# A change to a kernel

A Trainium2 kernel in raw Bass. Each change is traced through the code before it is run; then its result is given, and at the end why.

## The inputs

From the reference program:

~~~python
D_MODEL = 1024
BATCH = 1
SEQ = 512
DEPTH = 2
CHUNK = 64
Q_BLOCK = 128
D_FF = 2816
EPS = 1e-6
ROPE_BASE = 10000.0
ROPE_DIM = 32
MLA_HEADS = 8
MLA_Q_RANK = 256
MLA_KV_RANK = 128
MLA_NOPE = 64
MLA_ROPE = ROPE_DIM
MLA_V = 64
GLA_HEADS = 4
GLA_DK = 32
GLA_DV = 64
GLA_GATE_RANK = 16
GLA_TAU = 16.0
RET_HEADS = 4
RET_DK = ROPE_DIM
RET_DV = 64
MLA_WIDTH = MLA_HEADS * MLA_V
GLA_WIDTH = GLA_HEADS * GLA_DV
RET_WIDTH = RET_HEADS * RET_DV
MIX_WIDTH = MLA_WIDTH + GLA_WIDTH + RET_WIDTH
IN_SPLITS = (
    MLA_Q_RANK, MLA_KV_RANK, MLA_ROPE,
    GLA_HEADS * GLA_DK, GLA_HEADS * GLA_DK, GLA_WIDTH,
    GLA_GATE_RANK, GLA_WIDTH,
    RET_HEADS * RET_DK, RET_HEADS * RET_DK, RET_WIDTH,
    RET_WIDTH,
)
D_IN = sum(IN_SPLITS)
kernel_name = "hybrid_mla_gla_retention_macaron"
_drawn_inputs = setup_inputs
def setup_inputs(seed: int = 0) -> dict:
    key = jax.random.key(seed)
    ks = jax.random.split(key, 24)
    f32 = jnp.float32
    nrm = lambda k, shape, fan_in: jax.random.normal(k, shape, f32) * (fan_in ** -0.5)
    gain = lambda k, n: 1.0 + 0.02 * jax.random.normal(k, (DEPTH, n), f32)
    x = jax.random.normal(ks[0], (BATCH, SEQ, D_MODEL), f32)
    offset = jax.random.randint(ks[1], (BATCH, 1), 0, SEQ, dtype=jnp.int32)
    positions = offset + jnp.arange(SEQ, dtype=jnp.int32)[None, :]
    return {
        "x": x,
        "positions": positions,
        "ffn1_pre_g": gain(ks[2], D_MODEL),
        "ffn1_post_g": gain(ks[3], D_MODEL),
        "ffn1_w_gate": nrm(ks[4], (DEPTH, D_MODEL, D_FF), D_MODEL),
        "ffn1_w_up": nrm(ks[5], (DEPTH, D_MODEL, D_FF), D_MODEL),
        "ffn1_w_down": nrm(ks[6], (DEPTH, D_FF, D_MODEL), D_FF),
        "mix_pre_g": gain(ks[7], D_MODEL),
        "mix_post_g": gain(ks[8], D_MODEL),
        "w_in": nrm(ks[9], (DEPTH, D_MODEL, D_IN), D_MODEL),
        "mla_q_norm_g": gain(ks[10], MLA_Q_RANK),
        "mla_w_q_up": nrm(ks[11], (DEPTH, MLA_Q_RANK, MLA_HEADS * (MLA_NOPE + MLA_ROPE)), MLA_Q_RANK),
        "mla_kv_norm_g": gain(ks[12], MLA_KV_RANK),
        "mla_w_kv_up": nrm(ks[13], (DEPTH, MLA_KV_RANK, MLA_HEADS * (MLA_NOPE + MLA_V)), MLA_KV_RANK),
        "gla_w_gate_up": nrm(ks[14], (DEPTH, GLA_GATE_RANK, GLA_HEADS * GLA_DK), GLA_GATE_RANK),
        "gla_b_gate": 0.1 * jax.random.normal(ks[15], (DEPTH, GLA_HEADS * GLA_DK), f32),
        "gla_norm_g": gain(ks[16], GLA_DV),
        "ret_norm_g": gain(ks[17], RET_DV),
        "w_out": nrm(ks[18], (DEPTH, MIX_WIDTH, D_MODEL), MIX_WIDTH),
        "ffn2_pre_g": gain(ks[19], D_MODEL),
        "ffn2_post_g": gain(ks[20], D_MODEL),
        "ffn2_w_gate": nrm(ks[21], (DEPTH, D_MODEL, D_FF), D_MODEL),
        "ffn2_w_up": nrm(ks[22], (DEPTH, D_MODEL, D_FF), D_MODEL),
        "ffn2_w_down": nrm(ks[23], (DEPTH, D_FF, D_MODEL), D_FF),
    }
def setup_inputs(seed=0):
    import zlib
    import numpy as np
    out = dict(_drawn_inputs(seed))
    spreads = {}
    factors = {'mla_q_norm_g': 8.0,
     'mla_kv_norm_g': 7.035,
     'gla_norm_g': 14.664,
     'ret_norm_g': 15.744,
     'ffn2_pre_g': 3.818,
     'ffn2_post_g': 5.538}
    for name, (base, spread) in spreads.items():
        noise = np.random.default_rng([zlib.crc32(name.encode()), seed]).standard_normal(out[name].shape)
        drawn = base * np.exp(spread * noise) if base else spread * noise
        out[name] = __import__('jax').numpy.asarray(drawn.astype(out[name].dtype))
    for name, factor in factors.items():
        out[name] = (out[name] * factor).astype(out[name].dtype)
    return out
~~~

## The kernel

This version passes the check below. Parts that the changes do not touch are left out, as marked.

~~~python
from contextlib import ExitStack
import concourse.bass as bass
from concourse import mybir
ALU = mybir.AluOpType
ACT = mybir.ActivationFunctionType
F32 = mybir.dt.float32
F32R = mybir.dt.float32r
I32 = mybir.dt.int32
AX_X = mybir.AxisListType.X
P = 128
SEQ = 512
D = 1024
DT = D // P
DEPTH = 2
FF = 2816
FT = FF // P
CHUNK = 64
NCHUNK = SEQ // CHUNK
BLK = SEQ // P
EPS = 1e-6
TAU = 16.0
HEADS = 8
NOPE, ROPE, DV = 64, 32, 64
# ... lines 24 to 26 left out
GV = GH * DV
GATE_RANK = 16
MASKED = -3.0e38
FFN_PAIRS = FT + FT // 2
IN_PAIRS, OUT_PAIRS = 8, 4
# ... lines 32 to 37 stand in the diff
G_Q, G_KV, G_GLA, G_RET = 48, 50, 51, 52
GAINS = 53
C_ID = 0
# ... lines 41 to 44 left out
C_QDEC = C_LOW + CHUNK
C_KDEC = C_QDEC + CHUNK
C_CDEC = C_KDEC + CHUNK
# ... lines 48 to 61 stand in the diff
    with ctx:
        def sb(name, shape, dt=F32, stack=ctx):
            return stack.enter_context(nc.sbuf_tensor(name, shape, dt))
        per_layer, ahead = {}, {}
        def sem(name, times, before=0):
            made = ctx.enter_context(nc.semaphore(name))
            per_layer[made], ahead[made] = times, before
            return made
        def counter(layer):
            def due(semaphore, n):
                return layer * per_layer[semaphore] + n + ahead[semaphore]
            return due
        ps = ctx.enter_context(nc.psum_tensor("ps", [P, 8, 512], F32))
        x = sb("x", [P, DT, SEQ])
        xH = sb("xH", [P, DT, SEQ], F32R)
        xL = sb("xL", [P, DT, SEQ], F32R)
        raw = sb("raw", [P, 2, 2 * SLAB])
# ... lines 79 to 86 stand in the diff
        sq = sb("sq", [P, 2, SEQ])
        acc = sb("acc", [P, SEQ])
        ident = sb("ident", [P, P])
        ones = sb("ones", [P, 1])
        ones_row = sb("ones_row", [P, P])
        gains_all = sb("gains_all", [P, DEPTH, GAINS])
        gains = sb("gains", [P, GAINS])
        mean = sb("mean", [P, 32])
# ... lines 95 to 101 left out
        share = sb("share", [P, 2])
        with ExitStack() as hidden:
            hH = sb("hH", [P, FT, SEQ], F32R, hidden)
            hL = sb("hL", [P, FT, SEQ], F32R, hidden)
        mq = sb("mq", [P, 2, SEQ])
        ckv = sb("ckv", [P, SEQ])
        krgg = sb("krgg", [P, SEQ])
        gq = sb("gq", [P, SEQ])
        gk = sb("gk", [P, SEQ])
        rq = sb("rq", [P, SEQ])
# ... lines 112 to 118 stand in the diff
        wkv = sb("wkv", [P, HEADS * (NOPE + DV)])
        wgu = sb("wgu", [P, GH * DK])
        bias = sb("bias", [P, GH * DK])
        const = sb("const", [P, CONSTS])
        zg = sb("zg", [P, SEQ])
        eb = sb("eb", [P, SEQ])
        enb = sb("enb", [P, SEQ])
# ... lines 126 to 151 left out
        landed = [sem(f"pair_landed{i}", 16 * PAIRS // 2) for i in range(2)]
        wH_ready = sem("wH_ready", PAIRS)
# ... lines 154 to 173 stand in the diff
        hH_ready = sem("hH_ready", 2 * FT)
        hL_ready = sem("hL_ready", 2 * FT)
        dve_step = sem("dve_step", DVE_STEPS)
# ... lines 177 to 215 left out
        mixL_ready = sem("mixL_ready", 8)
# ... lines 217 to 230 left out
        turn_kept = sem("turn_kept", HEADS * BLK)
        head_done = sem("head_done", HEADS)
# ... lines 233 to 243 stand in the diff
                    sp.wait_ge(wL_ready, 2 * m + (slot - 1))
                    sp.dma_start(raw[:, slot, :], stream[2 * m + slot]).then_inc(landed[slot], 16)
            for n, k in enumerate(X_ORDER):
                sp.wait_ge(x_ready, ahead[x_ready] + DEPTH * per_layer[x_ready] - DT + n + 1)
                sp.dma_start(out[:, k, :], x[:, k, :]).then_inc(out_stored, 16)
            sp.wait_ge(out_stored, 16 * DT)
        @block.tensor
        def _(pe):
# ... lines 252 to 281 stand in the diff
                    for c in range(BLK):
                        last = mm(ps[:, bank, c * P:(c + 1) * P], rstd[:, c:c + 1].broadcast_to([P, P]), ident[:],
                                  start=True, stop=True)
                    last.then_inc(spread_ready, 1)
                def down_pair(p, slot, moving, first, last_pair):
                    pe.wait_ge(wH_ready, due(wH_ready, p + 1))
                    pe.wait_ge(wL_ready, due(wL_ready, p + 1))
                    for d in F_ORDER:
                        for j in range(2):
                            at = j * SLAB + d * P
                            h, l = moving[j]
                            last = three(ps[:, d, :], WH[:, slot, at:at + P], WL[:, slot, at:at + P], h, l,
                                         first and j == 0, last_pair and j == 1)
                        if last_pair and d != F_ORDER[-1]:
                            last.then_inc(f_ready, 1)
# ... lines 297 to 312 stand in the diff
                        pe.wait_ge(hL_ready, due(hL_ready, FT * f_stage + f + 2))
                        return [(hH[:, f + a, :], hL[:, f + a, :]) for a in range(2)]
                    for j in range(2):
                        down_pair(base + FT + j, (slot + j) % 2, hidden(j, 2 * j), j == 0, False)
                    with pe.Fori(1, FT // 4) as m:
                        for j in range(2):
                            down_pair(base + FT + 2 * m + j, (slot + j) % 2, hidden(j, 4 * m + 2 * j), False, False)
# ... lines 320 to 328 stand in the diff
                    def pair(i, banks, **kw):
                        tiles_pair(base + i, (slot + i) % 2, banks, **kw)
                    def values_pair(i, banks):
                        s = (slot + i) % 2
                        pe.wait_ge(wH_ready, due(wH_ready, base + i + 1))
                        pe.wait_ge(wL_ready, due(wL_ready, base + i + 1))
                        for b in range(BLK):
                            dst = ps[:, banks[b // 2], (b % 2) * GV:(b % 2 + 1) * GV]
                            for k in range(DT):
                                at, tok = k * GV, slice(b * P, (b + 1) * P)
                                mm(dst, xH[:, k, tok], WH[:, s, at:at + GV], start=k == 0, stop=False)
# ... lines 340 to 355 stand in the diff
                        last = mm(dst, ones_row[QK:QK + 1, :], bias[QK:QK + 1, :], start=False, stop=True)
                    last.then_inc(z_ready, 1)
                    values_pair(4, (2, 3))
                    pe.wait_ge(latent_sq, due(latent_sq, 3))
                    for c in range(BLK):
                        tok = slice(c * P, (c + 1) * P)
                        mm(ps[:, 6, c:c + 1], sq[:, 0, tok], ones[:], start=True, stop=False)
                        mm(ps[:, 6, c:c + 1], sq[:, 1, tok], ones[:], start=False, stop=True)
                        last = mm(ps[:, 6, 4 + c:5 + c], acc[:, tok], ones[:], start=True, stop=True)
                    last.then_inc(col_ready, 1)
# ... lines 366 to 374 left out
                    pe.wait_ge(rstd_ready, due(rstd_ready, norm + 2))
# ... lines 376 to 379 left out
                    last.then_inc(spread_ready, 1)
                    pair(7, (2, 3))
                    mm(ps[:, 5, :], rot, rq[:], start=True, stop=True).then_inc(rot_ready, 1)
                    pe.wait_ge(in_kept, due(in_kept, 10))
                    mm(ps[:, 0, :], rot, rk[:], start=True, stop=True).then_inc(rot_ready, 1)
                    mm(ps[0:QK, 1, :], rot[NOPE:QK, 0:QK], krgg[NOPE:QK, :], start=True, stop=True).then_inc(rot_ready, 1)
# ... lines 386 to 396 left out
                    for b in range(BLK):
                        banks = (4, 5) if b % 2 == 0 else (2, 3)
# ... lines 399 to 417 left out
                    def gr_values(b):
                        pe.wait_ge(gr_ready, due(gr_ready, b + 1))
                        for kind, (attn, state) in enumerate(((attn_g, s_gla), (attn_r, s_ret))):
                            for h in range(GH):
                                rows = slice(DV * (h % 2), DV * (h % 2 + 1))
                                bank = 2 * kind + h // 2
# ... lines 424 to 464 left out
                    def make_k(h):
# ... lines 466 to 469 left out
                        at = h * (NOPE + DV)
# ... lines 471 to 477 left out
                    for t in range(4):
                        for c in range(BLK):
                            for h in range(2):
                                at = t * 8 + 2 * c + h
# ... lines 482 to 534 left out
                    pe.wait_ge(mixL_ready, due(mixL_ready, 8))
# ... lines 536 to 544 left out
        def _(act):
            af = nc.scalar.activation
            steps = [0]
            with act.Fori(0, DEPTH) as layer:
                due = counter(layer)
                steps[0] = 0
                def link(instruction):
# ... lines 552 to 558 stand in the diff
                    af(WH[:, slot, :], raw[:, slot, :], ACT.Copy).then_inc(wH_ready, 1)
                def high_at(p):
                    high(p, p // 2, p % 2)
                def split_x(stage, p):
# ... lines 563 to 622 stand in the diff
                    act.dma_start(cos[:].bitcast(I32), positions.partition_broadcast(P)).then_inc(mix_landed, 16)
                    act.dma_start(wq[:, 0, :], w_q_up[layer, 0]).then_inc(mix_landed, 16)
                    act.dma_start(wq[:, 1, :], w_q_up[layer, 1]).then_inc(mix_landed, 16)
# ... lines 626 to 631 stand in the diff
                    af(sin[:], sin[:], ACT.Sin).then_inc(sine_ready, 1)
                    act.wait_ge(in_kept, due(in_kept, 3))
                    act.wait_ge(mean_ready, due(mean_ready, norm + 1))
                    for j in range(2):
                        af(sq[:, j, :], mq[:, j, :], ACT.Square).then_inc(latent_sq, 1)
                    af(acc[:], ckv[:], ACT.Square).then_inc(latent_sq, 1)
                    high_at(base + 4)
                    def keep_values(i):
                        banks = (2, 3) if i == 0 else (4, 5)
                        act.wait_ge(pair_done, due(pair_done, base + 5 + i))
                        for b in range(BLK):
                            last = af(v_tok[:, b, i * GV:(i + 1) * GV],
                                      ps[:, banks[b // 2], (b % 2) * GV:(b % 2 + 1) * GV], ACT.Copy,
                                      scale=rx_col[:, b:b + 1])
# ... lines 646 to 651 left out
                    af(kf[:], kf[:], ACT.Ln, bias=1.0).then_inc(soft_ready, 1)
# ... lines 653 to 655 left out
                    af(eb[:], ps[:, 7, :], ACT.Exp).then_inc(exp_ready, 1)
                    af(enb[:], ps[:, 7, :], ACT.Exp, scale=-1.0).then_inc(exp_ready, 1)
# ... lines 658 to 662 left out
                    for t in range(4):
                        act.wait_ge(in_kept, due(in_kept, 9 + t))
                        af(gates[t][:], gates[t][:], ACT.Silu).then_inc(gate_silu, 1)
# ... lines 666 to 668 left out
                    af(kt_gla[:].rearrange("p b f -> p (b f)"), ps[:, 6, :], ACT.Copy).then_inc(kt_kept, 1)
                    act.wait_ge(kt_psum, due(kt_psum, 2))
                    af(kt_ret[:].rearrange("p b f -> p (b f)"), ps[:, 7, :], ACT.Copy).then_inc(kt_kept, 1)
# ... lines 672 to 690 left out
                    def keep_q(h):
# ... lines 692 to 694 left out
                        af(qT[0:QK, h % 2, :], ps[0:QK, 0, :], ACT.Copy).then_inc(q_kept, 1)
                    def keep_k(h):
                        act.wait_ge(k_psum, due(k_psum, h + 1))
                        af(kT[0:NOPE, h % 2, :], ps[0:NOPE, 2, :], ACT.Copy).then_inc(k_kept, 1)
                    keep_q(0)
                    keep_k(0)
                    for t in range(4):
                        act.wait_ge(o_gated, due(o_gated, t + 1))
                        af(xH[:, 4 + t, :], o_tok[t][:], ACT.Copy).then_inc(mixH_ready, 1)
                    def exps(h, b):
                        n = h * BLK + b
                        width = (b + 1) * P
# ... lines 707 to 712 left out
                    def keep_turn(h, b):
# ... lines 714 to 717 left out
                        at = b * (b + 1) // 2 * P
                        af(probT[:, at:at + (b + 1) * P], ps[:, 5 + n % 2, 0:(b + 1) * P],
                           ACT.Copy).then_inc(turn_kept, 1)
                    for h in range(HEADS):
# ... lines 722 to 733 left out
                        if h % 2:
                            act.wait_ge(head_done, due(head_done, h + 1))
# ... lines 736 to 742 stand in the diff
        @block.vector
        def _(dve):
            tt, ts, stt = nc.vector.tensor_tensor, nc.vector.tensor_scalar, nc.vector.scalar_tensor_tensor
            steps = [0]
# ... lines 747 to 754 stand in the diff
                def link(instruction):
                    steps[0] += 1
                    instruction.then_inc(dve_step, 1)
                    dve.wait_ge(dve_step, due(dve_step, steps[0]))
                nc.vector.tensor_copy(gains[:], gains_all[:, bass.ds(layer, 1), :].rearrange("p a g -> p (a g)")).then_inc(gains_ready, 1)
                dve.wait_ge(gains_ready, due(gains_ready, 1))
                def lows(p, slot):
                    dve.wait_ge(wH_ready, due(wH_ready, p + 1))
# ... lines 763 to 779 stand in the diff
                    for j, dst in enumerate((gate, up)):
                        last = tt(dst[:], ps[:, banks[j], :], rstd_x[:], ALU.mult)
                    last.then_inc(gu_scaled, 1)
                    dve.wait_ge(silu_ready, due(silu_ready, n + 1))
# ... lines 784 to 850 stand in the diff
                    dve.wait_ge(mix_landed, due(mix_landed, 16 * 7))
                    link(nc.vector.tensor_copy(sin[:], cos[:].bitcast(I32)))
                    link(ts(sin[:], sin[:], inv_freq, None, ALU.mult))
                    link(ts(cos[:], sin[:], 1.0 / TWO_PI, ROUND, ALU.mult, ALU.add))
                    link(ts(cos[:], cos[:], ROUND, None, ALU.subtract))
                    for c in (C1, C2, C3):
                        link(stt(sin[:], cos[:], -c, sin[:], ALU.mult, ALU.add))
                    ts(sin[:], sin[:], 3.1415925, -3.1415925, ALU.min, ALU.max).then_inc(angle_ready, 1)
                    dve.wait_ge(pair_done, due(pair_done, base + 3))
# ... lines 860 to 864 left out
                    ts(cos[:], cos[:], -2.0, 1.0, ALU.mult, ALU.add).then_inc(rope_ready, 1)
                    dve.wait_ge(pair_done, due(pair_done, base + 4))
# ... lines 867 to 869 left out
                    dve.wait_ge(col_ready, due(col_ready, norm + 2))
                    ts(mean[:, 0:BLK], ps[:, 6, 0:BLK], 1.0 / QR, EPS, ALU.mult, ALU.add)
                    ts(mean[:, BLK:2 * BLK], ps[:, 6, BLK:2 * BLK], 1.0 / KVR, EPS, ALU.mult, ALU.add).then_inc(mean_ready, 1)
                    dve.wait_ge(z_ready, due(z_ready, 1))
                    dve.wait_ge(soft_ready, due(soft_ready, 1))
                    stt(zg[:], ps[:, 7, :], 0.0, kf[:], ALU.min, ALU.subtract).then_inc(log_ready, 1)
# ... lines 876 to 879 left out
                    dve.wait_ge(spread_ready, due(spread_ready, norm + 2))
                    for j in range(2):
                        stt(mq[:, j, :], mq[:, j, :], gains[:, G_Q + j:G_Q + j + 1], ps[:, 6, :], ALU.mult,
                            ALU.mult).then_inc(latent_ready, 1)
                    stt(ckv[:], ckv[:], gains[:, G_KV:G_KV + 1], ps[:, 4, :], ALU.mult, ALU.mult).then_inc(latent_ready, 1)
                    dve.wait_ge(exp_ready, due(exp_ready, 3))
                    tt(kf[:], gk[:], enb[:], ALU.mult).then_inc(k_ready, 1)
                    tt(kb[:], gk[:], eb[:], ALU.mult).then_inc(k_ready, 1)
                    tt(zg[:], zg[:], gk[:], ALU.mult).then_inc(k_ready, 1)
# ... lines 889 to 920 left out
                    for b in range(BLK):
                        banks = (4, 5) if b % 2 == 0 else (2, 3)
                        dve.wait_ge(ds_ready, due(ds_ready, b + 1))
                        for c in range(2 if b < BLK - 1 else 1):
# ... lines 925 to 929 left out
                            else:
                                at = n * CHUNK + CHUNK - 1
# ... lines 932 to 966 left out
                    dve.wait_ge(spread_ready, due(spread_ready, norm + 3))
                    dve.wait_ge(gate_silu, due(gate_silu, 4))
                    dve.wait_ge(o_kept, due(o_kept, 4))
                    for t in range(4):
                        g = G_GLA if t < 2 else G_RET
                        link(stt(o_tok[t][:], o_tok[t][:], gains[:, g:g + 1], ps[:, 4 + t, :], ALU.mult, ALU.mult))
                        tt(o_tok[t][:], o_tok[t][:], gates[t][:], ALU.mult).then_inc(o_gated, 1)
                    for t in range(4):
                        dve.wait_ge(mixH_ready, due(mixH_ready, t + 1))
                        tt(xL[:, 4 + t, :], o_tok[t][:], xH[:, 4 + t, :].bitcast(F32), ALU.subtract).then_inc(mixL_ready, 1)
                    def tops(h, b):
                        n = h * BLK + b
                        width = (b + 1) * P
# ... lines 980 to 983 left out
                        ts(minus_top[:, n % 2:n % 2 + 1], top[:, n % 2:n % 2 + 1], -(QK ** -0.5), None,
                           ALU.mult).then_inc(top_ready, 1)
                    def probs(h, b):
# ... lines 987 to 990 left out
                        ts(pr, pr, share[:, n % 2:n % 2 + 1], None, ALU.mult).then_inc(prob_ready, 1)
                    for h in range(HEADS):
# ... lines 993 to 1002 left out
                        if h % 2:
                            dve.wait_ge(mixH_ready, due(mixH_ready, 4 + h // 2 + 1))
                            tt(xL[:, h // 2, :], ps[:, 7, :], xH[:, h // 2, :].bitcast(F32),
# ... lines 1006 to 1022 stand in the diff
                def power(norm, width):
                    pool.wait_ge(mean_ready, due(mean_ready, norm + 1))
                    nc.gpsimd.tensor_tensor(rstd[:, 0:width], mean[:, 0:width], minus_half[:, 0:width],
                                            ALU.pow).then_inc(rstd_ready, 1)
                split_x(0)
                power(0, 4)
# ... lines 1029 to 1035 stand in the diff
                pool.wait_ge(cleared, due(cleared, 1))
                power(3, 8)
                def queries(b):
# ... lines 1039 to 1054 left out
                pool.sem_inc(pool_passed)
                for j in range(2):
                    if j:
                        pool.wait_ge(kpe_copied, due(kpe_copied, 1))
                        pool.sem_inc(pool_passed)
                    nc.gpsimd.tensor_copy(kT[NOPE:QK, j, :], krgg[NOPE:QK, :]).then_inc(kpe_copied, 1)
                pool.wait_ge(kpe_copied, due(kpe_copied, 2))
                pool.sem_inc(pool_passed)
# ... lines 1063 to 1066 left out
def pack(np, inputs):
# ... lines 1068 to 1072 left out
    for l in range(DEPTH):
# ... lines 1074 to 1081 left out
        at = np.cumsum([0, 256, 128, 32, 128, 128, 256, 16, 256, 128, 128, 256, 256])
        mq, mkv, mkr, gq, gk, gv, gg, gr, rq, rk, rv, rg = (int(a) for a in at[:-1])
# ... lines 1084 to 1142 left out
~~~

## The check

Each version is built for the chip and then run in the instruction-level simulator with its race detector on. The run must end, and the outputs must be finite and agree with the reference within bounds. A version can fail by a data race, a semaphore race, a deadlock, NaN or inf, wrong values, a read of memory that it has not written, or a refusal by the build. The simulator fills memory that was never written with NaN and refuses most reads of bytes that still belong to an earlier tile.

## Change 1, to the kernel above

~~~diff
--- before.py
+++ after.py
@@ -32,6 +32,7 @@
 MIX_PAIRS = IN_PAIRS + OUT_PAIRS
 PAIRS = 2 * FFN_PAIRS + MIX_PAIRS
 SLAB = 8 * P
+SQUARES = 2 * DT - 1
 NORMS = 8
 G_PRE = (0, 16, 32)
 G_POST = (8, 24, 40)
@@ -48,14 +49,14 @@
 C_HSEL = C_CDEC + 1
 C_INV = C_HSEL + 2
 CONSTS = C_INV + 1
-X_ORDER = [1, 0, 2, 3, 4, 5, 6, 7]
+X_ORDER = [0, 1, 2, 3, 4, 5, 6, 7]
 F_ORDER = [4, 5, 6, 7, 0, 1, 2, 3]
 TWO_PI = 6.283185307179586
 C1 = 6.28125
 C2 = 0.0019350051879882812
 C3 = TWO_PI - C1 - C2
 ROUND = 12582912.0
-DVE_STEPS = 158
+DVE_STEPS = 161
 ACT_STEPS = 2
 def hybrid_trunk(nc, x_in, positions, stream, gains_in, w_q_up, w_kv_up, w_gate_up, b_gate, consts, out):
     ctx = ExitStack()
@@ -79,8 +80,8 @@
         WH = sb("WH", [P, 2, 2 * SLAB], F32R)
         WL = sb("WL", [P, 2, 2 * SLAB], F32R)
         rstd_x = sb("rstd_x", [P, SEQ])
-        rstd_f = sb("rstd_f", [P, SEQ])
-        f0 = sb("f0", [P, SEQ])
+        f_last = sb("f_last", [P, SEQ])
+        gate3 = sb("gate3", [P, SEQ])
         gate = sb("gate", [P, SEQ])
         up = sb("up", [P, SEQ])
         xg = [gate, up]
@@ -112,7 +113,7 @@
         rk = sb("rk", [P, SEQ])
         o_tok = [gq, gk, rq, rk]
         v_tok = sb("v_tok", [P, BLK, 2 * GV])
-        gates = [gate, up, f0, rstd_f]
+        gates = [gate, up, f_last, gate3]
         cos = sb("cos", [P, SEQ])
         sin = sb("sin", [P, SEQ])
         wq = sb("wq", [P, 2, HEADS * QK])
@@ -154,20 +155,22 @@
         wL_ready = sem("wL_ready", PAIRS)
         pair_done = sem("pair_done", PAIRS, 2)
         start_landed = sem("start_landed", 0)
+        x_landed = [sem(f"x_landed{i}", 0) for i in range(4)]
         start_ready = sem("start_ready", 0)
         x_ready = sem("x_ready", 3 * DT, DT)
         gains_ready = sem("gains_ready", 1)
         xH_ready = sem("xH_ready", 3 * DT)
-        xL_ready = sem("xL_ready", 3 * DT)
+        xL0_ready = sem("xL0_ready", 3)
+        xL_ready = sem("xL_ready", 3 * (DT - 1))
         sq_ready = sem("sq_ready", 6 * DT)
-        sq_used = sem("sq_used", 6 * DT)
-        f0_ready = sem("f0_ready", 3)
+        sq_used = sem("sq_used", 3 * SQUARES)
+        f_last_kept = sem("f_last_kept", 3)
         f_ready = sem("f_ready", 3 * (DT - 1))
         col_ready = sem("col_ready", NORMS)
         mean_ready = sem("mean_ready", NORMS)
         rstd_ready = sem("rstd_ready", NORMS)
         spread_ready = sem("spread_ready", NORMS)
-        spread_kept = sem("spread_kept", 6)
+        spread_kept = sem("spread_kept", 3)
         gu_scaled = sem("gu_scaled", 2 * FT)
         silu_ready = sem("silu_ready", 2 * FT)
         h_ready = sem("h_ready", 2 * FT)
@@ -233,11 +236,15 @@
         block = ctx.enter_context(nc.Block())
         @block.sync
         def _(sp):
-            sp.dma_start(x[:], x_in).then_inc(start_landed, 16)
+            sp.dma_start(gains_all[:], gains_in.rearrange("l p g -> p l g")).then_inc(start_landed, 16)
+            sp.dma_start(raw[:, 0, :], stream[0]).then_inc(landed[0], 16)
+            for c in range(4):
+                sp.dma_start(x[:, 2 * c:2 * c + 2, :], x_in[:, 2 * c:2 * c + 2, :]).then_inc(x_landed[c], 16)
+            sp.dma_start(raw[:, 1, :], stream[1]).then_inc(landed[1], 16)
             sp.dma_start(ident[:], consts[:, C_ID:C_ID + P]).then_inc(start_landed, 16)
-            sp.dma_start(gains_all[:], gains_in.rearrange("l p g -> p l g")).then_inc(start_landed, 16)
-            for slot in range(2):
-                sp.dma_start(raw[:, slot, :], stream[slot]).then_inc(landed[slot], 16)
+            for c in range(4):
+                sp.wait_ge(x_landed[c], 16)
+                sp.sem_inc(x_ready, 2)
             with sp.Fori(1, DEPTH * PAIRS // 2) as m:
                 for slot in range(2):
                     sp.wait_ge(wH_ready, 2 * m + (slot - 1))
@@ -252,30 +259,47 @@
             mm = nc.tensor.matmul
             pe.sem_inc(pair_done, 2)
             pe.wait_ge(start_ready, 1)
-            pe.wait_ge(start_landed, 48)
+            pe.wait_ge(start_landed, 32)
             def three(dst, wh, wl, xh, xl, start, stop):
                 mm(dst, wh, xh, start=start, stop=False)
                 mm(dst, wh, xl, start=False, stop=False)
                 return mm(dst, wl, xh, start=False, stop=stop)
             with pe.Fori(0, DEPTH) as layer:
                 due = counter(layer)
-                def tiles_pair(p, slot, banks, widths=(P, P), split=None):
+                def first_pair(p, slot, banks, stage):
                     pe.wait_ge(wH_ready, due(wH_ready, p + 1))
                     pe.wait_ge(wL_ready, due(wL_ready, p + 1))
                     for n, k in enumerate(X_ORDER):
-                        if split is not None:
-                            pe.wait_ge(xH_ready, due(xH_ready, split + n + 1))
-                            pe.wait_ge(xL_ready, due(xL_ready, split + n + 1))
+                        pe.wait_ge(xH_ready, due(xH_ready, DT * stage + n + 1))
+                        for j in range(2):
+                            at = j * SLAB + k * P
+                            mm(ps[:, banks[j], :], WH[:, slot, at:at + P], xH[:, k, :], start=n == 0, stop=False)
+                            mm(ps[:, banks[j], :], WL[:, slot, at:at + P], xH[:, k, :], start=False, stop=False)
+                        if n == 0:
+                            pe.wait_ge(xL0_ready, due(xL0_ready, stage + 1))
+                        else:
+                            pe.wait_ge(xL_ready, due(xL_ready, (DT - 1) * stage + n))
+                        for j in range(2):
+                            at = j * SLAB + k * P
+                            last = mm(ps[:, banks[j], :], WH[:, slot, at:at + P], xL[:, k, :],
+                                      start=False, stop=n == DT - 1)
+                    last.then_inc(pair_done, 1)
+                def tiles_pair(p, slot, banks, widths=(P, P), spread_norm=None):
+                    pe.wait_ge(wH_ready, due(wH_ready, p + 1))
+                    pe.wait_ge(wL_ready, due(wL_ready, p + 1))
+                    for n, k in enumerate(X_ORDER):
+                        if n == DT // 2 and spread_norm is not None:
+                            spread(spread_norm, 6)
                         for j in range(2):
                             at = j * SLAB + k * P
                             last = three(ps[0:widths[j], banks[j], :], WH[:, slot, at:at + widths[j]],
                                          WL[:, slot, at:at + widths[j]], xH[:, k, :], xL[:, k, :],
                                          n == 0, n == DT - 1)
                     last.then_inc(pair_done, 1)
-                def columns(src, bank, squares):
+                def columns(bank, squares):
                     pe.wait_ge(sq_used, due(sq_used, squares))
                     for c in range(BLK):
-                        last = mm(ps[:, bank, c:c + 1], src[:, c * P:(c + 1) * P], ones[:], start=True, stop=True)
+                        last = mm(ps[:, bank, c:c + 1], acc[:, c * P:(c + 1) * P], ones[:], start=True, stop=True)
                     last.then_inc(col_ready, 1)
                 def spread(norm, bank):
                     pe.wait_ge(rstd_ready, due(rstd_ready, norm + 1))
@@ -297,16 +321,17 @@
                     last.then_inc(pair_done, 1)
                 def ffn(stage, f_stage, base, norm):
                     slot = base % 2
-                    for i in range(2):
-                        tiles_pair(base + i, (slot + i) % 2, (2 * i, 2 * i + 1),
-                                   split=DT * stage if i == 0 else None)
-                    columns(acc, 4, 2 * DT * stage + DT)
-                    spread(norm, 5)
-                    with pe.Fori(1, FT // 2) as i:
+                    first_pair(base, slot, (0, 7), stage)
+                    tiles_pair(base + 1, 1 - slot, (2, 3))
+                    columns(6, SQUARES * stage + DT)
+                    tiles_pair(base + 2, slot, (4, 5), spread_norm=norm)
+                    with pe.Fori(1, FT // 2 - 1) as i:
                         for j in range(2):
-                            pe.wait_ge(gu_scaled, due(gu_scaled, FT * f_stage + 2 * i + j - 1))
-                            tiles_pair(base + 2 * i + j, (slot + j) % 2, (2 * j, 2 * j + 1))
-                    pe.wait_ge(spread_kept, due(spread_kept, 2 * stage + 1))
+                            pe.wait_ge(gu_scaled, due(gu_scaled, FT * f_stage + 2 * i + j))
+                            tiles_pair(base + 2 * i + 1 + j, (slot + 1 + j) % 2, (2 * j, 2 * j + 1))
+                    pe.wait_ge(gu_scaled, due(gu_scaled, FT * (f_stage + 1) - 2))
+                    tiles_pair(base + FT - 1, 1 - slot, (0, 1))
+                    pe.wait_ge(spread_kept, due(spread_kept, stage + 1))
                     pe.wait_ge(gu_scaled, due(gu_scaled, FT * (f_stage + 1)))
                     def hidden(j, f):
                         pe.wait_ge(hH_ready, due(hH_ready, FT * f_stage + f + 2))
@@ -320,9 +345,17 @@
                     down_pair(base + FT + FT // 2 - 1, slot, hidden(0, FT - 2), False, True)
                     after(stage, norm + 1)
                 def after(stage, norm):
-                    pe.wait_ge(f0_ready, due(f0_ready, stage + 1))
-                    columns(acc, 0, 2 * DT * (stage + 1))
-                    spread(norm, 0)
+                    pe.wait_ge(f_last_kept, due(f_last_kept, stage + 1))
+                    pe.wait_ge(sq_used, due(sq_used, SQUARES * (stage + 1)))
+                    for c in range(BLK):
+                        mm(ps[:, 7, c:c + 1], acc[:, c * P:(c + 1) * P], ones[:], start=c == 0, stop=False,
+                           skip_group_check=True)
+                    pe.wait_ge(sq_ready, due(sq_ready, 2 * DT * (stage + 1)))
+                    for c in range(BLK):
+                        last = mm(ps[:, 7, c:c + 1], sq[:, 1, c * P:(c + 1) * P], ones[:], start=False, stop=True,
+                                  skip_group_check=True)
+                    last.then_inc(col_ready, 1)
+                    spread(norm, 7)
                 def mixer(base, norm):
                     stage = 1
                     slot = base % 2
@@ -340,16 +373,15 @@
                                 mm(dst, xH[:, k, tok], WL[:, s, at:at + GV], start=False, stop=False)
                                 last = mm(dst, xL[:, k, tok], WH[:, s, at:at + GV], start=False, stop=k == DT - 1)
                         last.then_inc(pair_done, 1)
-                    pair(0, (0, 1), split=DT * stage)
+                    first_pair(base, slot, (0, 7), stage)
                     pair(1, (2, 3), widths=(P, QK + GATE_RANK))
-                    columns(acc, 6, 2 * DT * stage + DT)
-                    spread(norm, 7)
-                    pair(2, (4, 5))
+                    columns(6, SQUARES * stage + DT)
+                    pair(2, (4, 5), spread_norm=norm)
                     pe.wait_ge(in_kept, due(in_kept, 2))
                     pair(3, (0, 1))
                     pe.wait_ge(in_kept, due(in_kept, 4))
                     pe.wait_ge(mix_landed, due(mix_landed, 16 * 7))
-                    pe.wait_ge(spread_kept, due(spread_kept, 3))
+                    pe.wait_ge(spread_kept, due(spread_kept, 2))
                     for b in range(BLK):
                         dst = ps[:, 7, b * P:(b + 1) * P]
                         mm(dst, krgg[QK:QK + GATE_RANK, b * P:(b + 1) * P], wgu[QK:QK + GATE_RANK, :], start=True, stop=False)
@@ -552,7 +584,6 @@
                     steps[0] += 1
                     instruction.then_inc(act_step, 1)
                     act.wait_ge(act_step, due(act_step, steps[0]))
-                act.wait_ge(gains_ready, due(gains_ready, 1))
                 def high(p, m, slot):
                     act.wait_ge(landed[slot], due(landed[slot], 16 * (m + 1)))
                     act.wait_ge(pair_done, due(pair_done, p - 1))
@@ -563,60 +594,63 @@
                     for n, k in enumerate(X_ORDER):
                         act.wait_ge(x_ready, due(x_ready, DT * stage + n + 1 - DT))
                         g = gains[:, G_PRE[stage] + k:G_PRE[stage] + k + 1]
-                        af(xH[:, k, :], x[:, k, :], ACT.Copy, scale=g)
-                        if n >= 2:
-                            act.wait_ge(xL_ready, due(xL_ready, DT * stage + n - 1))
-                        af(xg[n % 2][:], x[:, k, :], ACT.Copy, scale=g).then_inc(xH_ready, 1)
+                        last = af(xH[:, k, :], x[:, k, :], ACT.Copy, scale=g)
+                        if n:
+                            if n >= 3:
+                                act.wait_ge(xL_ready, due(xL_ready, (DT - 1) * stage + n - 2))
+                            last = af(xg[n % 2][:], x[:, k, :], ACT.Copy, scale=g)
+                        last.then_inc(xH_ready, 1)
                     high_at(p)
                     for n, k in enumerate(X_ORDER):
-                        square(2 * DT * stage + n, x[:, k, :])
-                def square(n, src):
+                        square(n, SQUARES * stage, x[:, k, :])
+                def square(n, used, src):
                     if n >= 2:
-                        act.wait_ge(sq_used, due(sq_used, n - 1))
+                        act.wait_ge(sq_used, due(sq_used, used + n - 1))
                     af(sq[:, n % 2, :], src, ACT.Square).then_inc(sq_ready, 1)
-                def keep_spread(norm, kept, dst, bank, scale):
+                def keep_spread(stage, norm):
                     act.wait_ge(spread_ready, due(spread_ready, norm + 1))
-                    af(dst[:], ps[:, bank, :], ACT.Copy, scale=scale).then_inc(spread_kept, 1)
+                    af(rstd_x[:], ps[:, 6, :], ACT.Copy).then_inc(spread_kept, 1)
                 def hidden(n, f):
                     act.wait_ge(gu_scaled, due(gu_scaled, n + 1))
                     af(gate[:], gate[:], ACT.Silu).then_inc(silu_ready, 1)
                     act.wait_ge(h_ready, due(h_ready, n + 1))
                     af(hH[:, f, :], up[:], ACT.Copy).then_inc(hH_ready, 1)
-                def after(stage, norm, scale, p):
+                def after(stage, p):
                     for n, d in enumerate(F_ORDER):
                         if n < DT - 1:
                             act.wait_ge(f_ready, due(f_ready, (DT - 1) * stage + n + 1))
                         else:
                             act.wait_ge(pair_done, due(pair_done, p + 1))
-                        square(2 * DT * stage + DT + n, ps[:, d, :])
-                    keep_spread(norm, 0, rstd_f, 0, scale)
+                        square(n, SQUARES * stage + DT, ps[:, d, :])
                 def ffn(stage, f_stage, base, norm):
+                    n0 = FT * f_stage
                     if stage == 0:
                         high_at(base)
+                        act.wait_ge(gains_ready, due(gains_ready, 1))
                     split_x(stage, base + 1)
-                    keep_spread(norm, 0, rstd_x, 5, 1.0)
                     high_at(base + 2)
-                    hidden(FT * f_stage, 0)
-                    slot = (base + 1) % 2
-                    with act.Fori(1, FT // 2) as i:
+                    high_at(base + 3)
+                    keep_spread(stage, norm)
+                    hidden(n0, 0)
+                    hidden(n0 + 1, 1)
+                    high_at(base + 4)
+                    hidden(n0 + 2, 2)
+                    with act.Fori(1, FT // 2 - 1) as i:
                         for j in range(2):
-                            f = 2 * i + j - 1
-                            p = base + 2 + f
-                            high(p, (base + 1 + j) // 2 + i, (base + 1 + j) % 2)
-                            hidden(FT * f_stage + f, f)
+                            f = 2 * i + 1 + j
+                            high(base + 2 + f, (base + 3 + j) // 2 + i, (base + 3 + j) % 2)
+                            hidden(n0 + f, f)
                     high_at(base + FT + 1)
-                    hidden(FT * (f_stage + 1) - 1, FT - 1)
+                    hidden(n0 + FT - 1, FT - 1)
                     with act.Fori(1, FT // 4) as m:
                         for j in range(2):
-                            p = base + FT + 2 * m + j
-                            high(p, (base + FT + j) // 2 + m, (base + FT + j) % 2)
+                            high(base + FT + 2 * m + j, (base + FT + j) // 2 + m, (base + FT + j) % 2)
                     high_at(base + FT + FT // 2 - 1)
                     if stage == 0:
                         high_at(base + FT + FT // 2)
-                    after(stage, norm + 1, 0.5, base + FFN_PAIRS - 1)
+                    after(stage, base + FFN_PAIRS - 1)
                 def mixer(base, norm):
                     split_x(1, base + 1)
-                    keep_spread(norm, 0, rstd_x, 7, 1.0)
                     act.dma_start(const[:], consts).then_inc(mix_landed, 16)
                     act.dma_start(wgu[QK:QK + GATE_RANK, :], w_gate_up[layer]).then_inc(mix_landed, 16)
                     act.dma_start(bias[QK:QK + 1, :], b_gate[layer]).then_inc(mix_landed, 16)
@@ -626,6 +660,7 @@
                     act.dma_start(wkv[:], w_kv_up[layer]).then_inc(mix_landed, 16)
                     high_at(base + 2)
                     high_at(base + 3)
+                    keep_spread(1, norm)
                     act.wait_ge(angle_ready, due(angle_ready, 1))
                     af(cos[:], sin[:], ACT.Sin, scale=0.5).then_inc(sine_ready, 1)
                     act.wait_ge(sine_ready, due(sine_ready, 1))
@@ -736,7 +771,7 @@
                             af(xH[:, h // 2, :], ps[:, 7, :], ACT.Copy).then_inc(mixH_ready, 1)
                     for i in range(2, OUT_PAIRS + 1):
                         high_at(base + IN_PAIRS + i)
-                    after(1, norm + 3, 1.0, base + MIX_PAIRS - 1)
+                    after(1, base + MIX_PAIRS - 1)
                 ffn(0, 0, 0, 0)
                 mixer(FFN_PAIRS, 2)
                 ffn(2, 1, FFN_PAIRS + MIX_PAIRS, 6)
@@ -747,8 +782,7 @@
             nc.vector.memset(ones[:], 1.0)
             nc.vector.memset(ones_row[:], 1.0)
             nc.vector.memset(minus_half[:], -0.5).then_inc(start_ready, 1)
-            dve.wait_ge(start_landed, 48)
-            dve.sem_inc(x_ready, DT)
+            dve.wait_ge(start_landed, 32)
             with dve.Fori(0, DEPTH) as layer:
                 due = counter(layer)
                 steps[0] = 0
@@ -763,17 +797,21 @@
                     tt(WL[:, slot, :], raw[:, slot, :], WH[:, slot, :].bitcast(F32), ALU.subtract).then_inc(wL_ready, 1)
                 def low_at(p):
                     lows(p, p % 2)
-                def sum_squares(n0):
-                    for n in range(DT):
-                        dve.wait_ge(sq_ready, due(sq_ready, n0 + n + 1))
-                        if n:
-                            dve.wait_ge(sq_used, due(sq_used, n0 + n))
-                            tt(acc[:], acc[:], sq[:, (n0 + n) % 2, :], ALU.add).then_inc(sq_used, 1)
-                        else:
-                            nc.vector.tensor_copy(acc[:], sq[:, (n0 + n) % 2, :]).then_inc(sq_used, 1)
-                def mean_of(norm, bank, width):
+                def add_square(n, ready, used):
+                    dve.wait_ge(sq_ready, due(sq_ready, ready + n + 1))
+                    if n:
+                        dve.wait_ge(sq_used, due(sq_used, used + n))
+                        tt(acc[:], acc[:], sq[:, n % 2, :], ALU.add).then_inc(sq_used, 1)
+                    else:
+                        nc.vector.tensor_copy(acc[:], sq[:, 0, :]).then_inc(sq_used, 1)
+                def mean_of(norm, bank, scale, eps):
                     dve.wait_ge(col_ready, due(col_ready, norm + 1))
-                    ts(mean[:, 0:BLK], ps[:, bank, 0:BLK], 1.0 / width, EPS, ALU.mult, ALU.add).then_inc(mean_ready, 1)
+                    ts(mean[:, 0:BLK], ps[:, bank, 0:BLK], scale, eps, ALU.mult, ALU.add).then_inc(mean_ready, 1)
+                def low_first(stage):
+                    dve.wait_ge(xH_ready, due(xH_ready, DT * stage + 1))
+                    g = gains[:, G_PRE[stage]:G_PRE[stage] + 1]
+                    stt(xL[:, 0, :], x[:, 0, :], g, xH[:, 0, :].bitcast(F32), ALU.mult,
+                        ALU.subtract).then_inc(xL0_ready, 1)
                 def hidden(n, f, banks, first=False):
                     if not first:
                         dve.wait_ge(hL_ready, due(hL_ready, n))
@@ -784,67 +822,70 @@
                     tt(up[:], gate[:], up[:], ALU.mult).then_inc(h_ready, 1)
                     dve.wait_ge(hH_ready, due(hH_ready, n + 1))
                     tt(hL[:, f, :], up[:], hH[:, f, :].bitcast(F32), ALU.subtract).then_inc(hL_ready, 1)
-                def after(stage, norm, width):
-                    n0 = 2 * DT * stage + DT
-                    for n in range(DT):
-                        dve.wait_ge(sq_ready, due(sq_ready, n0 + n + 1))
-                        if n:
-                            dve.wait_ge(sq_used, due(sq_used, n0 + n))
-                            tt(acc[:], acc[:], sq[:, (n0 + n) % 2, :], ALU.add).then_inc(sq_used, 1)
-                        else:
-                            nc.vector.tensor_copy(acc[:], sq[:, (n0 + n) % 2, :]).then_inc(sq_used, 1)
-                        if F_ORDER[n] == 0:
-                            if stage == 1:
-                                dve.wait_ge(mixL_ready, due(mixL_ready, 8))
-                            nc.vector.tensor_copy(f0[:], ps[:, 0, :]).then_inc(f0_ready, 1)
-                    mean_of(norm, 0, D)
-                    dve.wait_ge(spread_kept, due(spread_kept, 2 * stage + 2))
+                def after(stage, norm, share):
+                    for n in range(DT - 1):
+                        add_square(n, 2 * DT * stage + DT, SQUARES * stage + DT)
+                        if F_ORDER[n] == 7:
+                            nc.vector.tensor_copy(f_last[:], ps[:, 7, :]).then_inc(f_last_kept, 1)
+                    mean_of(norm, 7, 1.0 / (D * share * share), EPS / (share * share))
+                    dve.wait_ge(spread_ready, due(spread_ready, norm + 1))
+                    link(nc.vector.tensor_copy(gate3[:], ps[:, 7, :]))
                     for n, k in enumerate(X_ORDER):
-                        src = f0[:] if k == 0 else ps[:, k, :]
-                        link(tt(acc[:], src, rstd_f[:], ALU.mult))
+                        src = f_last[:] if k == 7 else ps[:, k, :]
+                        link(tt(acc[:], src, gate3[:], ALU.mult))
                         g = G_POST[stage] + k
                         stt(x[:, k, :], acc[:], gains[:, g:g + 1], x[:, k, :], ALU.mult,
                             ALU.add).then_inc(x_ready, 1)
                         dve.wait_ge(x_ready, due(x_ready, DT * stage + n + 1))
+                        if n == 1 and stage < 2:
+                            low_first(stage + 1)
                 def ffn(stage, f_stage, base, norm):
                     n0 = FT * f_stage
                     if stage == 0:
                         low_at(base)
+                        low_first(0)
                     low_at(base + 1)
-                    sum_squares(2 * DT * stage)
-                    mean_of(norm, 4, D)
+                    for n in range(DT):
+                        add_square(n, 2 * DT * stage, SQUARES * stage)
                     low_at(base + 2)
-                    dve.wait_ge(spread_kept, due(spread_kept, 2 * stage + 1))
-                    hidden(n0, 0, (0, 1), first=True)
-                    with dve.Fori(1, FT // 2) as i:
+                    mean_of(norm, 6, 1.0 / D, EPS)
+                    low_at(base + 3)
+                    dve.wait_ge(spread_kept, due(spread_kept, stage + 1))
+                    hidden(n0, 0, (0, 7), first=True)
+                    hidden(n0 + 1, 1, (2, 3))
+                    low_at(base + 4)
+                    dve.wait_ge(pair_done, due(pair_done, base + 3))
+                    hidden(n0 + 2, 2, (4, 5))
+                    with dve.Fori(1, FT // 2 - 1) as i:
                         for j in range(2):
-                            f = 2 * i + j - 1
-                            lows(base + 2 + f, (base + 1 + j) % 2)
+                            f = 2 * i + 1 + j
+                            lows(base + 2 + f, (base + 3 + j) % 2)
                             dve.wait_ge(pair_done, due(pair_done, base + f + 1))
-                            hidden(n0 + f, f, (2, 3) if j == 0 else (0, 1))
+                            hidden(n0 + f, f, (2 * j, 2 * j + 1))
                     low_at(base + FT + 1)
                     dve.wait_ge(pair_done, due(pair_done, base + FT))
-                    hidden(n0 + FT - 1, FT - 1, (2, 3))
+                    hidden(n0 + FT - 1, FT - 1, (0, 1))
                     with dve.Fori(1, FT // 4) as m:
                         for j in range(2):
                             lows(base + FT + 2 * m + j, (base + FT + j) % 2)
                     low_at(base + FT + FT // 2 - 1)
                     if stage == 0:
                         low_at(base + FT + FT // 2)
-                    after(stage, norm + 1, D)
+                    after(stage, norm + 1, 0.5)
                 def mixer(base, norm):
                     low_at(base + 1)
-                    sum_squares(2 * DT)
-                    mean_of(norm, 6, D)
+                    for n in range(DT):
+                        add_square(n, 2 * DT, SQUARES)
                     low_at(base + 2)
+                    mean_of(norm, 6, 1.0 / D, EPS)
                     low_at(base + 3)
                     def keep(bank, dst, r0=0, r1=P):
                         tt(dst[r0:r1], ps[r0:r1, bank, :], rstd_x[r0:r1, :], ALU.mult).then_inc(in_kept, 1)
-                    dve.wait_ge(spread_kept, due(spread_kept, 3))
+                    dve.wait_ge(spread_kept, due(spread_kept, 2))
                     nc.vector.tensor_copy(rx_col[:], rstd[:, 0:BLK])
                     dve.wait_ge(pair_done, due(pair_done, base + 1))
                     keep(0, mq[:, 0, :])
-                    keep(1, mq[:, 1, :])
+                    keep(7, mq[:, 1, :])
                     dve.wait_ge(pair_done, due(pair_done, base + 2))
                     keep(2, ckv)
                     keep(3, krgg, NOPE, QK + GATE_RANK)
@@ -1006,17 +1047,18 @@
                                ALU.subtract).then_inc(mixL_ready, 1)
                     for i in range(OUT_PAIRS + 1):
                         low_at(base + IN_PAIRS + i)
-                    after(1, norm + 3, D)
+                    after(1, norm + 3, 1.0)
                 ffn(0, 0, 0, 0)
                 mixer(FFN_PAIRS, 2)
                 ffn(2, 1, FFN_PAIRS + MIX_PAIRS, 6)
+                print("STEPS", steps)
         @block.gpsimd
         def _(pool):
             pool.wait_ge(start_ready, 1)
             with pool.Fori(0, DEPTH) as layer:
                 due = counter(layer)
                 def split_x(stage):
-                    for n, k in enumerate(X_ORDER):
+                    for n, k in enumerate(X_ORDER[1:], 1):
                         pool.wait_ge(xH_ready, due(xH_ready, DT * stage + n + 1))
                         nc.gpsimd.tensor_tensor(xL[:, k, :], xg[n % 2][:], xH[:, k, :].bitcast(F32),
                                                 ALU.subtract).then_inc(xL_ready, 1)
@@ -1029,7 +1071,7 @@
                 power(1, 4)
                 split_x(1)
                 power(2, 4)
-                pool.wait_ge(spread_kept, due(spread_kept, 3))
+                pool.wait_ge(spread_kept, due(spread_kept, 2))
                 pool.sem_inc(pool_passed)
                 nc.gpsimd.memset(attn_g[:].rearrange("p h i -> p (h i)"), 0.0)
                 nc.gpsimd.memset(qx[:].rearrange("p a b h i -> p (a b h i)"), 0.0).then_inc(cleared, 1)
~~~

### Trace

1. The diff, hunk by hunk.
 - `SQUARES = 15`; `X_ORDER` becomes 0..7; `DVE_STEPS` goes 158 to 161.
 - `f_last` and `gate3` replace `f0` and `rstd_f`, also in `gates`.
 - New semaphores: `x_landed` x4, `xL0_ready`, `f_last_kept`. New per-layer counts: `xL_ready` 21, `sq_used` 45, `spread_kept` 3.
 - SP: loads reordered, x in four chunks, `sem_inc(x_ready, 2)`.
 - PE: `first_pair`, spread inside `tiles_pair`, `columns` on bank 6, new FFN bank rotation, `after` on bank 7.
 - ACT: `gains_ready` moved; split, squares and high order changed.
 - DVE: `low_first`, `add_square`, `after`, FFN schedule, `keep(7, ...)`.
 - Pool: split starts at tile 1; its `spread_kept` wait becomes 2.

2. Start. Can ACT read x before it lands? SP waits `x_landed[c] >= 16`, each semaphore serving one DMA, then adds 2. ACT's stage 0 wait is 0+n+1-8+8 = n+1, so n=0,1 need chunk 0 and n=7 needs 8. The first DVE increment of `x_ready` comes in `after(0)`, downstream of ACT having seen 8, so the two incrementers do not mix. `start_landed` carries two DMAs, 32 in all, and both waiters ask for 32. ACT waits `gains_ready` before its first gain read. Output waits still reach 8+48-8+n+1 with matching order.

3. `xL[:, 0]`. Who writes it now? DVE: `low_first` waits `xH_ready` 8*stage+1 and computes x*g-xH from SBUF fp32 operands. PE waits `xL0_ready` stage+1. In `after`, it runs at n=1, after `wait_ge(x_ready, ...)` for tiles 0 and 1. ACT reaches the next split's n=0 needing only tile 0, so there is no cycle. Old PE reads of xL[0] ended before `col_ready`, which DVE has passed. Layer 1, stage 0 gets its call from `ffn(0, ...)`; `stage < 2` prevents a double one. Count is 3 per layer.

4. `xg` reuse. n=1 writes `up`, n=2 `gate`, n=3 `up` again after `xL_ready` 7*stage+1, which is Pool's read for n=1. At n=7 the wait is 5, Pool's n=5 read. PE waits 7*stage+n, reaching 7 before DVE reuses either buffer. Good.

5. Squares. First group: adds 0..7 give 8; second: adds 0..6 give 7; total 15. ACT's n=7 in `after` waits 15*stage+8+6, so the n=5 reader of slot 1 is done. PE then waits `sq_ready` 16*(stage+1) for sq[:,1]. Does the next group's unguarded n=0,1 overwrite a live slot? ACT first waits `x_ready`, which DVE raises after `spread_ready`, hence after both the n=6 add and PE's read of slot 1. The second group begins after `f_ready`, behind PE's wait for 8 adds.

6. `after` on bank 7. ACT squares banks 4,5,6,7,0...; DVE copies bank 7 only after `add_square(3)`, whose `sq_ready` wait shows that ACT's bank 7 read has ended. PE waits `f_last_kept` and 15 adds before writing. Accumulation: c=0 has `start=True`, clearing the bank's bits; c=1..3 find them clear and overwrite. The Trainium skill's PSUM page describes this idiom for disjoint columns. The sq matmuls then add. The sums are the full eight squares. The spread overwrites bank 7 after mean and rstd; DVE copies it to `gate3` with a link.

7. Scale. mean/(share²)+EPS/(share²), to the power -0.5, equals share*rstd: 0.5 for the FFNs, 1.0 for the mixer, as before. Links rise by one per `after`, three per layer: 158+3 = 161, agreeing with the constant.

8. Next stage banks. PE's `first_pair` writes bank 0 after `xH_ready` n=0, which follows DVE's read of ps[0] for tile 0. Bank 7 was last read for `gate3`, earlier still. DVE meanwhile reads banks 1..6. Pair 1 on (2,3) follows all eight xH, hence every DVE read.

9. FFN spread. Could PE hang in pair base+2? Its middle waits for rstd 0: DVE does eight adds, `low_at(base+2)`, `mean_of`; high(base+2) needs only pair base done. Then high(base+3) needs pair base+1 done, which precedes the spread. `keep_spread` reads bank 6 while PE writes (4,5). DVE's hidden 0 and 1 read (0,7) and (2,3) with no pair wait of their own; `spread_kept` implies the spread, issued after both pairs, and the skill's TensorE page says that matmuls complete in program order.

10. FFN loop, FT//2-1 = 10, i=1..9, pairs base+3..base+20. f=3 on (0,1) waits gu 2; bank 0's old reader is gu 1. f=4 on (2,3) waits 3; old reader gu 2. f=5 on (0,1) waits 4, exactly f=3's reader. f=20 on (2,3) waits 19, f=18's reader. f=21 on (0,1) waits 20, f=19's reader. DVE banks match: 2j,2j+1, last (0,1). `high` index: (base+3+j)//2+i equals p//2 for p=base+3+j+2i. DVE's low(base+4) needs high(base+4), needing pair base+2, which waits on nothing later. In the loop, high(base+2+f) needs pair base+f, whose gu wait is f-1, met by hidden f-2. No cycle. Down pairs wait for all gu and `spread_kept` stage+1.

11. Mixer. Pair 0 lands in (0,7), and `keep(0)`, `keep(7)` bring `in_kept` to 2 before pair 3 overwrites (0,1). Gate logits write bank 7 after `in_kept` 4 and `spread_kept` 2. Bank 6's latent columns follow `latent_sq`, after ACT's `keep_spread`. `rx_col` is copied after `spread_kept` 2, before rstd changes. Pool's memset wait of 2 is the same mixer event that 3 used to name.

12. Names and room. `f_last` and `gate3` have the sizes of the two removed buffers and lie outside the `hidden` region that later buffers reuse. `gates[2]`, `gates[3]` are used after `after(0)` on DVE and before the mixer's `f_last` copy, which follows the gated outputs. The left-out lines might call changed helpers; nothing printed shows one.

13. The riskiest accesses are the bank 7 accumulation in `after`, closed by `f_last_kept`, `sq_used` 15 and `sq_ready` 16, and the shifted bank rotation, closed by the gu waits of step 10. No fault stands, so the forecast is a pass, with small residual doubt about unprinted lines.

Verdict before the run: it passes the check (chance of passing: 88 in 100).

### Result

The version passed the check.

## Why change 1 passed

A near version failed with a data race:

~~~text
PsumBankConflict: PSUM bank conflict (core 0): PE WRITE(ps) and the earlier DVE READ(ps) both use PSUM bank 1, partitions 0-31, and nothing orders them: the earlier instruction is DVE instruction #149 and engine PE is only synchronized with DVE instructions through #148.
Prior Instruction I-4772 : DVE TensorTensor wait:S[x_ready]>=R[DVE_tmp_4769] out=[dt.float32@acc_set:[[512, 128], [1, 512]]] in=[dt.float32@ps_set+512:[[4096, 128], [1, 512]], dt.float32@gate3_set:[[512, 128], [1, 512]]] op=AluOpType.mult  update:S[dve_step]++1
[cut]
~~~

From that version to this one (the hunks that bear on the fault; 3 others are left out):

~~~diff
--- before.py
+++ after.py
@@ -290,5 +290,5 @@
                     for n, k in enumerate(X_ORDER):
                         if n == DT // 2 and spread_norm is not None:
-                            spread(spread_norm, 7)
+                            spread(spread_norm, 6)
                         for j in range(2):
                             at = j * SLAB + k * P
@@ -322,5 +322,5 @@
                 def ffn(stage, f_stage, base, norm):
                     slot = base % 2
-                    first_pair(base, slot, (0, 1), stage)
+                    first_pair(base, slot, (0, 7), stage)
                     tiles_pair(base + 1, 1 - slot, (2, 3))
                     columns(6, SQUARES * stage + DT)
@@ -374,5 +374,5 @@
                                 last = mm(dst, xL[:, k, tok], WH[:, s, at:at + GV], start=False, stop=k == DT - 1)
                         last.then_inc(pair_done, 1)
-                    first_pair(base, slot, (0, 1), stage)
+                    first_pair(base, slot, (0, 7), stage)
                     pair(1, (2, 3), widths=(P, QK + GATE_RANK))
                     columns(6, SQUARES * stage + DT)
@@ -610,5 +610,5 @@
                 def keep_spread(stage, norm):
                     act.wait_ge(spread_ready, due(spread_ready, norm + 1))
-                    af(rstd_x[:], ps[:, 7, :], ACT.Copy).then_inc(spread_kept, 1)
+                    af(rstd_x[:], ps[:, 6, :], ACT.Copy).then_inc(spread_kept, 1)
                 def hidden(n, f):
                     act.wait_ge(gu_scaled, due(gu_scaled, n + 1))
@@ -852,5 +852,5 @@
                     low_at(base + 3)
                     dve.wait_ge(spread_kept, due(spread_kept, stage + 1))
-                    hidden(n0, 0, (0, 1), first=True)
+                    hidden(n0, 0, (0, 7), first=True)
                     hidden(n0 + 1, 1, (2, 3))
                     low_at(base + 4)
@@ -886,5 +886,5 @@
                     dve.wait_ge(pair_done, due(pair_done, base + 1))
                     keep(0, mq[:, 0, :])
-                    keep(1, mq[:, 1, :])
+                    keep(7, mq[:, 1, :])
                     dve.wait_ge(pair_done, due(pair_done, base + 2))
                     keep(2, ckv)
~~~

The weakest place is the start of `first_pair`. `after` computes `tt(acc[:], src, gate3[:], ALU.mult)` tile by tile, while PE already starts the next stage once `xH_ready` shows tile 0 split. That chain orders PE behind DVE's work on tile 0 only. The matmuls with `WH` and `WL` of both banks come before the `xL0_ready` wait, so the second bank must be free by then too.

`first_pair(base, slot, (0, 7), stage)` keeps this right. Bank 0 was read for tile 0. Bank 7 was last read by `tensor_copy(gate3[:], ps[:, 7, :])`, before tile 0; tile 7 comes from `f_last`.

The near version used `(0, 1)`. DVE #149 reads `ps_set+512`, which is bank 1, as the tile 1 product, and PE is synchronized only through #148. The message names no PE instruction; likely it is the first write of bank 1 in `first_pair`.

The rest of the bank change follows. `hidden(n0, 0, (0, 7), first=True)` and `keep(7, mq[:, 1, :])` read the new bank, and the spread moves to bank 6 because bank 7 still holds the pair's result.

The rule comes from the message and from the Trainium skill's PSUM page: two engines on one bank and quadrant need ordering. By that page the near version would also risk `PSUM_COLLISION` on trn2; not run.

The trace in hindsight. The forecast was right. Step 8 decided it: it put bank 0 behind DVE's tile 0 read, bank 7 behind the `gate3` read, and noted that "DVE meanwhile reads banks 1..6". That is exactly the conflict the near version met in bank 1. Step 10 covers the return to `(0, 1)`: the pair for f=3 waits for 2 `gu_scaled`, and f=21 waits for 20, f=19's reader. Step 7's count of one more link per `after` gives 161.

Step 12 leaves a doubt about left-out helpers; the pass settles it for the simulator only. Step 9 traces the spread's place in the third pair for the FFN, while step 11 does not repeat that trace for the mixer.

To carry over. When a stage starts on the first finished tile of the stage before, list every PSUM bank its first matmuls write and check that the other engine's last read of each comes before the signal for that first tile. A bank read for a later tile is not covered by that signal.
